# A change to a kernel

A Trainium2 kernel in Tile. Each change is traced through the code before it is run; then its result is given, and at the end why.

## The inputs

From the reference program:

~~~python
D_MODEL = 2048
BATCH = 1
SEQ = 256
DEPTH = 1
DEC_BATCH = 1
DEC_SEQ = 64
PAST_LEN = 128
CHUNK = 64
Q_BLOCK = 128
EPS = 1e-6
NEG = -1e30
N_BRANCH = 4
BRANCH_W = D_MODEL // 4
HEAD_D = 64
H_A = BRANCH_W // HEAD_D
H_B = BRANCH_W // HEAD_D
N_PREV_CHUNKS = 8
B_REACH = N_PREV_CHUNKS * CHUNK
REL_CLIP = 256
H_C = BRANCH_W // (2 * HEAD_D)
T5_BUCKETS = 32
T5_MAX_DIST = 512
H_D = BRANCH_W // HEAD_D
MLA_NOPE = 64
MLA_ROPE = 32
MLA_V = 64
Q_LORA = 3 * D_MODEL // 16
KV_LORA = D_MODEL // 16
ROPE_THETA = 10000.0
MLA_SCALE = (MLA_NOPE + MLA_ROPE) ** -0.5
IN_WIDTHS = (3 * BRANCH_W, 3 * BRANCH_W, 3 * BRANCH_W, Q_LORA + KV_LORA + MLA_ROPE,
             N_BRANCH * BRANCH_W, N_BRANCH * D_MODEL)
D_IN = sum(IN_WIDTHS)
SPLIT_POINTS = tuple(int(c) for c in np.cumsum(IN_WIDTHS)[:-1])
kernel_name = 'hybrid_streaming_encoder_step'
_first_inputs = setup_inputs
_narrow_inputs = setup_inputs
~~~

The reference program's inputs, by name, type and shape:

~~~text
x_prompt: float32 [1, 256, 2048]
x_sample: float32 [1, 64, 2048]
cache_sb_k: float32 [1, 1, 128, 8, 64]
cache_sb_v: float32 [1, 1, 128, 8, 64]
cache_band_k: float32 [1, 1, 128, 8, 64]
cache_band_v: float32 [1, 1, 128, 8, 64]
cache_diff_k: float32 [1, 1, 128, 4, 2, 64]
cache_diff_v: float32 [1, 1, 128, 4, 128]
cache_mla_ckv: float32 [1, 1, 128, 128]
cache_mla_krope: float32 [1, 1, 128, 32]
norm_pre: float32 [1, 2048]
norm_post: float32 [1, 2048]
w_in: float32 [1, 2048, 15392]
band_bias: float32 [1, 513, 8]
t5_table: float32 [32, 4]
diff_lambda: float32 [1, 4, 64]
diff_subln: float32 [1, 128]
mla_q_norm: float32 [1, 384]
mla_w_q_up: float32 [1, 384, 768]
mla_kv_norm: float32 [1, 128]
mla_w_kv_up: float32 [1, 128, 1024]
w_branch: float32 [1, 4, 512, 2048]
w_out: float32 [1, 2048, 2048]
~~~

## The kernel

This version passes the check below. Parts that the changes do not touch are left out, as marked.

~~~python
import math
from contextlib import ExitStack
import numpy as np
import concourse.bass as bass
import concourse.tile as tile
from concourse import mybir
from concourse._compat import with_exitstack
F32 = mybir.dt.float32
F32R = mybir.dt.float32r
AF = mybir.ActivationFunctionType
OP = mybir.AluOpType
AX = mybir.AxisListType
D = 2048
KC = D // 128
SP = 256
SS = 64
T = SP + SS
PAST = 128
EPS = 1e-6
NEG = -1e30
DIN = 15392
# ... lines 22 to 35 stand in the diff
    ce[:, C_MD:C_MD + 128] = i[:, None] < i[None, :]
    m = (i[:64, None] < i[None, :64]).astype(np.float32)
    ce[:64, C_MS:C_MS + 64] = m
    ce[:64, C_MS + 64:C_MS + 128] = m
    inv = np.float32(10000.0) ** (-np.arange(0, 32, 2, dtype=np.float32) / np.float32(32))
    pos = np.concatenate([np.arange(SP), PAST + np.arange(SS)]).astype(np.float32)
    ang = pos[None, :] * inv[:, None]
    cos, sin = np.cos(ang), np.sin(ang)
    for b in (0, 64):
        ce[b:b + 64, C_CS:C_CS + T] = np.concatenate([cos, cos, -sin, sin])
    rel = np.arange(384) - 255
    n = np.abs(rel)
    nf = np.maximum(n, 1).astype(np.float32)
    large = 8 + (np.log(nf / np.float32(8)) / np.float32(math.log(64.0)) * np.float32(8)).astype(np.int32)
    bucket = np.where(rel > 0, 16, 0) + np.where(n < 8, n, np.minimum(large, 15))
    ce[bucket, C_OH + np.arange(384)] = 1.0
    return cp, ce
@with_exitstack
def hybrid_streaming_kernel(ctx, tc, ins, outs):
    nc = tc.nc
    ctx.enter_context(tc.manual_schedule())
    PSUM = bass.MemoryType.PSUM
    def flat(ap, spec):
        return ap.rearrange(spec)
    x_p = flat(ins["x_prompt"], "b s d -> (b s) d")
    x_s = flat(ins["x_sample"], "b s d -> (b s) d")
# ... lines 62 to 64 left out
    w_qup = ins["w_qup"]
    w_kr = ins["w_kr"]
    w_kvup = flat(ins["mla_w_kv_up"], "l r e -> (l r) e")
    o_xp = flat(outs["xp"], "b s d -> (b s) d")
    o_xs = flat(outs["xs"], "b s d -> (b s) d")
    def rows(ap):
        names = "l b s" + "".join(" d%d" % i for i in range(len(ap.shape) - 3))
        tail = " ".join("d%d" % i for i in range(len(ap.shape) - 3))
        return ap.rearrange(f"{names} -> (l b s) ({tail})")
    O = {k: rows(v) for k, v in outs.items() if k not in ("xp", "xs")}
    CK = {"A": rows(ins["cache_sb_k"]), "B": rows(ins["cache_band_k"]), "C": rows(ins["cache_diff_k"])}
    CV = {"A": rows(ins["cache_sb_v"]), "B": rows(ins["cache_band_v"]), "C": rows(ins["cache_diff_v"])}
    c_ckv = rows(ins["cache_mla_ckv"])
    c_kr = rows(ins["cache_mla_krope"])
    OUTK = {"A": ("sb_k_p", "sb_k_s"), "B": ("band_k_p", "band_k_s"), "C": ("diff_k_p", "diff_k_s")}
    OUTV = {"A": ("sb_v_p", "sb_v_s"), "B": ("band_v_p", "band_v_s"), "C": ("diff_v_p", "diff_v_s")}
    cpool = ctx.enter_context(tc.tile_pool(name="cpool", bufs=1))
    wpool = ctx.enter_context(tc.tile_pool(name="wpool", bufs=1))
    xpool = ctx.enter_context(tc.tile_pool(name="xpool", bufs=1))
    sgpool = ctx.enter_context(tc.tile_pool(name="sgpool", bufs=1))
    dpool = ctx.enter_context(tc.tile_pool(name="dpool", bufs=1, space=bass.MemoryType.DRAM))
    psm = ctx.enter_context(tc.tile_pool(name="psm", bufs=2, space=PSUM))
    psa = ctx.enter_context(tc.tile_pool(name="psa", bufs=4, space=PSUM))
    def att():
        return psa.tile([128, 512], F32, name="att", tag="att", bufs=4)
# ... lines 90 to 113 stand in the diff
        r = rbc[rows, i:i + 1, cols]
        return r if n == 1 else r.to_broadcast([rows.stop - rows.start, n, w])
    def scaled(out, ps, n, i=0, rows=slice(0, 128), cols=slice(0, T)):
        nc.vector.tensor_tensor(out, ps, rb(n, i, rows, cols), op=OP.mult)
    NRAW, NHL = 4, 3
    units = []
    def std_unit(src, kn, cols, mm, post=None):
        units.append(dict(src=src, kn=kn, cols=cols, mm=mm, post=post))
    def emit_load(u):
        n = u["kn"] * u["cols"]
        raw = wpool.tile([128, 1024], F32, name="raw", tag="raw", bufs=NRAW)
        nc.sync.dma_start(raw[:, :n].rearrange("p (k c) -> p k c", k=u["kn"]),
                          u["src"].rearrange("(k p) c -> p k c", p=128))
        u["raw"] = raw
    def emit_split(u):
        n = u["kn"] * u["cols"]
        hi = wpool.tile([128, 1024], F32R, name="whi", tag="whi", bufs=NHL)
        raw = u["raw"][:, :n]
        if u.get("pack"):
            hl = hi.rearrange("p (k o c) -> p k o c", o=2, c=u["cols"])
            raw = raw.rearrange("p (k c) -> p k c", c=u["cols"])
            nc.scalar.activation(hl[:, :, 0, :], raw, AF.Copy)
# ... lines 136 to 145 left out
        nc.vector.tensor_tensor(l, raw, h.bitcast(F32), op=OP.subtract)
        u["hi"], u["lo"] = hi, lo
    def mm3(out, wh, wl, xh, xl, first, last):
        nc.tensor.matmul(out, wh, xh, start=first, stop=False)
        nc.tensor.matmul(out, wh, xl, start=False, stop=False)
        nc.tensor.matmul(out, wl, xh, start=False, stop=last)
    def group(wsrc, r0, c0, KN, xh, xl, post, x0=0, pers=4):
        box = {}
        def mk(j):
            def mm(u):
                if j == 0:
                    box["ps"] = psm.tile([128, 2, 512], F32, name="pm", tag="pm", bufs=2)
# ... lines 158 to 160 left out
                for kk in range(pers):
                    k = j * pers + kk
                    for m in range(2):
                        mm3(ps[:, m, :T], h[:, kk, m * 128:(m + 1) * 128], l[:, kk, m * 128:(m + 1) * 128],
                            xh()[:, x0 + k, :], xl()[:, x0 + k, :], k == 0, k == KN - 1)
            return mm
        for j in range(KN // pers):
            last = j == KN // pers - 1
            std_unit(wsrc[r0 + j * pers * 128:r0 + (j + 1) * pers * 128, c0:c0 + 256], pers, 256, mk(j),
                     (lambda: post(box["ps"])) if last else None)
    XH, XL = (lambda: xhi), (lambda: xlo)
# ... lines 172 to 184 stand in the diff
            except StopIteration:
                gens.remove(g)
    class Queue(list):
        def append(self, g):
            super().append([g, 0])
    light, heavy = Queue(), Queue()
    def defer(fn, n=2):
        later.append([slot[0] + n, fn])
    def run_background():
        for e in list(later):
            if e[0] <= slot[0]:
# ... lines 196 to 202 stand in the diff
        p1 = p1_ctx.enter_context(tc.tile_pool(name="p1", bufs=1))
# ... lines 204 to 210 stand in the diff
        R["tri"] = ce[:, C_TRI:C_TRI + 128]
        mdz = p1.tile([128, 256], F32, name="mdz")
        nc.gpsimd.memset(mdz, 0.0)
        nc.gpsimd.memset(mdz[0:64, 192:256], NEG)
# ... lines 215 to 217 left out
        nc.scalar.dma_start(sm[:, 0:3], ins["mla_q_norm"].rearrange("l (k p) -> p (l k)", p=128))
        nc.scalar.dma_start(sm[:, 3:4], ins["mla_kv_norm"].rearrange("l (k p) -> p (l k)", p=128))
        nc.scalar.dma_start(sm[:, 4:5], ins["diff_subln"].rearrange("l (k p) -> p (l k)", p=128))
        dl = ins["diff_lambda"].rearrange("l i d -> (l i d)")
# ... lines 222 to 226 left out
        nc.scalar.dma_start(tab[0:32, :], ins["t5_table"])
        R["tab"] = tab
        scr = dpool.tile([128, 12, 384], F32, name="scr")
        R["scr"] = scr
        bb = ins["bb"]
# ... lines 232 to 237 stand in the diff
        nc.vector.tensor_tensor(pr, lv[:, :, 0, :], lv[:, :, 1, :], op=OP.mult)
        nc.vector.tensor_reduce(sm[:, 8:10], pr, axis=AX.X, op=OP.add)
        nc.scalar.activation(sm[:, 10:12], sm[:, 8:10], AF.Exp)
        nc.vector.tensor_tensor(sm[:, 12:13], sm[:, 11:12], sm[:, 10:11], op=OP.subtract)
        nc.vector.tensor_scalar(sm[:, 13:14], sm[:, 12:13], -LAM_INIT, None, op0=OP.add)
        nc.vector.memset(sm[:, 14:15], 1.0)
        nc.vector.tensor_copy(sm[64:128, 14:15], sm[64:128, 13:14])
        nc.vector.tensor_scalar(sm[:, 15:16], sm[:, 4:5], 1.0 - LAM_INIT, None, op0=OP.mult)
        yield
        ps = att()
        nc.tensor.matmul(ps[0:4, :384], R["tab"], R["oh"], start=True, stop=True)
# ... lines 249 to 255 left out
    def toeplitz(dst, h, c0, n, r=128):
        s = R["scr"][0, h]
        nc.gpsimd.dma_start(dst, bass.AP(tensor=s.tensor, offset=s.offset + 127 + c0,
                                         ap=[[12 * 384 - 1, r], [1, n]]))
    def load_bias(heads):
        p1 = R["p1"]
# ... lines 262 to 272 left out
    def copy_on(i, out, in_):
        if i % 2 == 0:
            nc.vector.tensor_copy(out, in_)
        else:
            nc.scalar.activation(out, in_, AF.Copy)
# ... lines 278 to 294 left out
        for (blk, dst, src, kr) in (
                (0, (0, 256), 0, 128), (1, (128, 256), 256, 128)):
# ... lines 297 to 314 left out
    def gate_post(n, m0):
        def post(ps):
            s = R["p1"].tile([128, 2, T], F32, name="sg1", tag="sg1", bufs=1)
            scaled(s, ps[:, :, :T], 2)
            fresh = not done.get(("o", n, m0)) and not done.get(("o", n, m0 + 1))
            if fresh:
                nc.scalar.activation(gate[:, n, m0:m0 + 2, :], s, AF.Silu)
            else:
                nc.scalar.activation(s, s, AF.Silu)
            for i in range(2):
                m = m0 + i
                if done.get(("o", n, m)):
                    nc.vector.tensor_tensor(gate[:, n, m, :], gate[:, n, m, :], s[:, i, :], op=OP.mult)
                elif not fresh:
                    nc.vector.tensor_copy(gate[:, n, m, :], s[:, i, :])
                done[("g", n, m)] = True
        return post
    def transposes_pt(z):
        p1 = R["p1"]
        zt = p1.tile([128, 1024], F32, name="zt", tag="t1", bufs=2)
        for j in range(2):
            tp = att()
            for b in range(3):
                nc.tensor.transpose(tp[:, b * 128:(b + 1) * 128], z[:, j * 384 + b * 128:j * 384 + (b + 1) * 128], ident)
            copy_on(j, zt[:, j * 384:(j + 1) * 384], tp[:, :384])
        tp = att()
        nc.tensor.transpose(tp[:, 0:128], z[:, 832:960], ident)
        nc.tensor.transpose(tp[:, 128:256], z[:, 768:896], ident)
        copy_on(1, zt[:, 768:1024], tp[:, 0:256])
# ... lines 344 to 353 stand in the diff
        z = p1.tile([128, 1024], F32, name="z", tag="t0", bufs=2)
        mx = p1.tile([128, 16], F32, name="mx", tag="mx", bufs=4)
        st = p1.tile([128, 16], F32, name="st", tag="st", bufs=4)
        S = [att(), att()]
        SSp = att()
        if kind == "D":
# ... lines 360 to 366 left out
            scale = MLA_SCALE
        else:
# ... lines 369 to 373 left out
            scale = 1.0
        softmax_front(S, SSp, bias, bsamp, scale, z, mx, st)
        yield 1
        rs = st[:, 8:13]
        nc.vector.reciprocal(rs, st[:, 0:5])
# ... lines 379 to 397 left out
        tp = att()
# ... lines 399 to 401 left out
        tp = att()
# ... lines 403 to 414 left out
        nc.vector.tensor_tensor(oc[:, 0, 256:320], oc[:, 0, 256:320], o[:, 320:384], op=OP.add)
        nc.scalar.activation(oc[:, 1, :], oc[:, 0, :], AF.Square)
        yield 2
        ps = att()
        nc.tensor.matmul(ps[:, :T], ones, oc[:, 1, :], start=True, stop=True)
        rnorm(oc[:, 2, :], ps[:, :T], 128)
        yield
        nc.vector.scalar_tensor_tensor(oc[:, 0, :], oc[:, 0, :], sm[:, 15:16], oc[:, 2, :], op0=OP.mult, op1=OP.mult)
        put(n, 2 * hf + p, oc[:, 0, :])
    def rnorm(dst, ss, n):
        nc.scalar.activation(dst, ss, AF.Sqrt, bias=eps, scale=1.0 / n)
        nc.vector.reciprocal(dst, dst)
    def attn_stick(n, hf, p, q, k, v):
        p1 = R["p1"]
        t0 = p1.tile([128, 1024], F32, name="a0", tag="t0", bufs=2)
        t1 = p1.tile([128, 1024], F32, name="a1", tag="t1", bufs=2)
        t2 = p1.tile([128, 1024], F32, name="a2", tag="t2", bufs=2)
        S = [att(), att(), att()]
# ... lines 433 to 435 left out
                             start=True, stop=True)
        nc.tensor.matmul(S[2][:, 0:128], k[:, p, 320:448], qblk(q, p), start=True, stop=True)
        nc.tensor.matmul(S[2][:, 128:256], k[:, p, 256:384], qblk(q, p), start=True, stop=True)
        rg = ((0, 384), (384, 768), (768, 1024))
# ... lines 440 to 446 stand in the diff
        nc.vector.tensor_tensor(t2, t2, t0, op=OP.add)
        nc.vector.tensor_tensor(t1, t1, t0, op=OP.subtract)
        def mask(t):
            d = t[:, 0:768].rearrange("p (j b c) -> p j b c", j=2, b=3)[:, :, 0:3:2, :]
            md = R["ce"][:, C_MD:C_MD + 128].rearrange("p (j b c) -> p j b c", j=1, b=1).to_broadcast([128, 2, 2, 128])
            nc.vector.tensor_tensor(d, d, md, op=OP.mult)
            nc.vector.tensor_tensor(t[:, 896:1024], t[:, 896:1024], R["ce"][:, C_MS:C_MS + 128], op=OP.mult)
        mask(t2)
        yield 2
        L = [att(), att(), att()]
        tri = R["tri"]
        for j in range(2):
            a = j * 384
            nc.tensor.matmul(L[j][:, 0:256], tri, t2[:, a:a + 256], start=True, stop=False)
            nc.tensor.matmul(L[j][:, 128:256], ones, t2[:, a + 256:a + 384], start=False, stop=True)
            nc.tensor.matmul(L[j][:, 256:384], tri, t2[:, a + 256:a + 384], start=True, stop=True)
        nc.tensor.matmul(L[2][:, 0:128], tri, t2[:, 768:896], start=True, stop=False)
        nc.tensor.matmul(L[2][:, 0:128], ones, t2[:, 896:1024], start=False, stop=True)
        nc.tensor.matmul(L[2][:, 128:256], tri, t2[:, 896:1024], start=True, stop=True)
# ... lines 466 to 468 left out
        yield
        mask(t1)
        yield 2
        pv64(t1, v, p * 128, n, 2 * hf + p, False)
    def half_branch(kind, n, hf, col):
        H = {}
        def post_q(ps):
# ... lines 476 to 480 left out
            scaled(q[0:64, :, 0:320], ps[0:64, :, :T], 2, 1, h0)
            scaled(q[64:128, :, 384:640], ps[64:128, :, 0:256], 2, 1, h1, slice(0, 256))
            scaled(q[64:128, :, 320:384], ps[64:128, :, 256:320], 2, 1, h1, slice(256, 320))
            H["q"] = q
            kp = p1.tile([128, 256], F32, name="kp", tag="kp", bufs=2)
            nc.gpsimd.dma_start(kp, CK[kind][:, hf * 256:hf * 256 + 256])
            H["kp"] = kp
        def post_k(ps):
            p1 = R["p1"]
            k = p1.tile([128, 2, 448], F32, name="k", tag="k", bufs=5)
            H["k"] = k
            scaled(k[:, :, 0:320], ps[:, :, :T], 2)
# ... lines 493 to 507 stand in the diff
                r0 = 64 if kind == "B" else 0
                nc.sync.dma_start(O[OUTK[kind][1]][r0:r0 + 64, c0:c0 + 256], kst[0:64, 2, :])
            defer(store)
            yield
            tp = att()
            for p in range(2):
                nc.tensor.transpose(tp[:, p * 128:(p + 1) * 128], H["kp"][:, p * 128:(p + 1) * 128], ident)
            nc.scalar.activation(k[:, :, 320:448], tp[:, 0:256].rearrange("p (a c) -> p a c", a=2), AF.Copy)
# ... lines 516 to 522 stand in the diff
            nc.gpsimd.dma_start(v[:, 2, :], CV[kind][:, hf * 256:hf * 256 + 256])
# ... lines 524 to 537 stand in the diff
                r0 = 64 if kind == "B" else 0
                nc.sync.dma_start(O[OUTV[kind][1]][r0:r0 + 64, c0:c0 + 256], v[0:64, 3, :])
            defer(store)
            for p in range(2):
                if kind == "A":
                    heavy.append(attn_stick(n, hf, p, H["q"], H["k"], v))
                elif kind == "B":
# ... lines 545 to 553 stand in the diff
        M["qd"] = p1.tile([128, 3, T], F32, name="qd", tag="t0", bufs=2)
        M["kvd"] = p1.tile([128, 3, T], F32, name="kvd", tag="t1", bufs=2)
        scaled(M["kvd"][:, 0:1, :], ps[:, 1:2, :T], 1)
        scaled(M["qd"][:, 2:3, :], ps[:, 0:1, :T], 1)
        nc.scalar.activation(M["kvd"][:, 1, :], M["kvd"][:, 0, :], AF.Square)
        cs = p1.tile([128, 160], F32, name="ckvst", tag="lvst")
        nc.gpsimd.dma_start(cs[:, 0:128], c_ckv)
        nc.gpsimd.dma_start(cs[:, 128:160], c_kr)
        M["cs"] = cs
        M["kr"] = sgpool.tile([96, 448], F32, name="kr", tag="sg", bufs=4)
        light.append(kv_norm())
    def kv_norm():
        p1 = R["p1"]
        yield 2
        kvd = M["kvd"]
        ps = att()
        nc.tensor.matmul(ps[:, :T], ones, kvd[:, 1, :], start=True, stop=True)
        rnorm(kvd[:, 2, :], ps[:, :T], 128)
        nc.vector.scalar_tensor_tensor(kvd[:, 0, :], kvd[:, 0, :], R["sm"][:, 3:4], kvd[:, 2, :], op0=OP.mult, op1=OP.mult)
        M["ch"] = sgpool.tile([128, 448], F32R, name="ch", tag="sg", bufs=4)
        M["cl"] = sgpool.tile([128, 448], F32R, name="cl", tag="sg", bufs=4)
        nc.scalar.activation(M["ch"][:, 0:T], kvd[:, 0, :], AF.Copy)
        nc.vector.tensor_tensor(M["cl"][:, 0:T], kvd[:, 0, :], M["ch"][:, 0:T].bitcast(F32), op=OP.subtract)
        yield
        tp = att()
        nc.tensor.transpose(tp[:, 0:128], M["cs"][:, 0:128], ident)
        nc.tensor.transpose(tp[0:32, 128:256], M["cs"][:, 128:160], ident)
# ... lines 581 to 583 left out
        nc.vector.tensor_tensor(M["cl"][:, T:448], pc, M["ch"][:, T:448].bitcast(F32), op=OP.subtract)
        nc.vector.tensor_copy(M["kr"][64:96, T:448], tp[0:32, 128:256])
        yield
        tp = att()
# ... lines 588 to 597 left out
    def post_d0(ps):
        p1 = R["p1"]
        qd = M["qd"]
        scaled(qd[:, 0:2, :], ps[:, :, :T], 2)
        sq = p1.tile([128, 3, T], F32, name="sq", tag="t2", bufs=2)
# ... lines 603 to 605 left out
    def q_norm():
        p1 = R["p1"]
        yield 2
        qd, sq = M["qd"], M["sq"]
        ps = att()
# ... lines 611 to 614 left out
        M["qh"] = p1.tile([128, 3, T], F32R, name="qh", tag="t1", bufs=2)
        M["ql"] = p1.tile([128, 3, T], F32R, name="ql", tag="t2", bufs=2)
# ... lines 617 to 620 left out
        nc.vector.tensor_tensor(M["ql"], qd, M["qh"].bitcast(F32), op=OP.subtract)
    def krope_units():
        box = {}
        def mk(j):
            def mm(u):
                if j == 0:
                    box["ps"] = psm.tile([128, 2, 512], F32, name="pm", tag="pm", bufs=2)
# ... lines 628 to 633 left out
            return mm
        def post():
            p1, ps, ce, kr = R["p1"], box["ps"], R["ce"], M["kr"]
            ka = p1.tile([96, 2, T], F32, name="ka", tag="rt", bufs=1)
            nc.scalar.activation(ka[0:64, 0, :], ps[64:128, 0, :T], AF.Copy)
            nc.vector.tensor_tensor(ka[0:64, 0, :], ka[0:64, 0, :], ps[0:64, 0, :T], op=OP.add)
            nc.vector.tensor_tensor(ka[0:64, 0, :], ka[0:64, 0, :], rbc[0:64, 0, :], op=OP.mult)
            nc.vector.tensor_tensor(kr[64:96, 0:T], ka[0:32, 0, :], ce[0:32, C_CS:C_CS + T], op=OP.mult)
            nc.vector.tensor_tensor(ka[64:96, 1, :], ka[32:64, 0, :], ce[32:64, C_CS:C_CS + T], op=OP.mult)
            nc.vector.tensor_tensor(kr[64:96, 0:T], kr[64:96, 0:T], ka[64:96, 1, :], op=OP.add)
            light.append(prep())
        def prep():
# ... lines 646 to 652 stand in the diff
            ks = p1.tile([128, 3, 32], F32, name="krst", tag="krst")
            nc.vector.tensor_copy(ks[:, 0:2, :], tp[:, 0:64].rearrange("p (a c) -> p a c", a=2))
            nc.vector.tensor_copy(ks[0:64, 2, :], tp[0:64, 64:96])
            def store():
                nc.sync.dma_start(O["krope_p"].rearrange("(t p) c -> p t c", p=128), ks[:, 0:2, :])
                nc.sync.dma_start(O["krope_s"], ks[0:64, 2, :])
            defer(store)
# ... lines 660 to 692 stand in the diff
            h = u["hi"][:, :768].rearrange("p (k c) -> p k c", c=256)
            l = u["lo"][:, :768].rearrange("p (k c) -> p k c", c=256)
            ps = psm.tile([128, 2, 512], F32, name="pm", tag="pm", bufs=2)
            box["ps"] = ps
            for j in range(2):
                for k in range(3):
                    mm3(ps[:, j, :T], h[:, k, j * 128:(j + 1) * 128], l[:, k, j * 128:(j + 1) * 128],
                        M["qh"][:, k, :], M["ql"][:, k, :], k == 0, k == 2)
        def post():
            p1, ps, ce = R["p1"], box["ps"], R["ce"]
            if p % 2 == 0:
                M["q"] = p1.tile([96, 4, T], F32, name="qm", tag="q", bufs=3)
            q = M["q"]
            i = 2 * (p % 2)
            c = ce[64:96, C_CS:C_CS + T].rearrange("p (o c) -> p o c", o=1).to_broadcast([32, 2, T])
            s = ce[96:128, C_CS:C_CS + T].rearrange("p (o c) -> p o c", o=1).to_broadcast([32, 2, T])
            t = p1.tile([96, 2, T], F32, name="rt", tag="rt", bufs=1)
            nc.scalar.activation(q[0:64, i:i + 2, :], ps[0:64, :, :T], AF.Copy)
# ... lines 711 to 740 stand in the diff
    SG = {}
    def merge_post(n):
        def post(ps):
            s = sgpool.tile([128, 2, T], F32, name="sg", tag="sg", bufs=4)
            scaled(s, ps[:, :, :T], 2)
            nc.scalar.activation(s, s, AF.Sigmoid)
            SG[n] = s
        return post
    def open_phase2():
        while light or heavy or later:
            slot[0] += 1
# ... lines 752 to 754 left out
        P2["ghi"] = pool.tile([128, 16, T], F32R, name="ghi")
        P2["glo"] = pool.tile([128, 16, T], F32R, name="glo")
        P2["yhi"] = pool.tile([128, 16, T], F32R, name="yhi")
        P2["ylo"] = pool.tile([128, 16, T], F32R, name="ylo")
        P2["pool"] = pool
    def split_gated(n):
        def fn():
            g = gate[:, n]
            h, l = P2["ghi"][:, 4 * n:4 * n + 4, :], P2["glo"][:, 4 * n:4 * n + 4, :]
            for m in range(4):
                nc.scalar.activation(h[:, m], g[:, m], AF.Copy)
                nc.vector.tensor_tensor(l[:, m], g[:, m], h[:, m].bitcast(F32), op=OP.subtract)
        return fn
    def branch_post(i, n, dp):
        def post(ps):
            pool = P2["pool"]
            if i == 0:
                P2["acc"] = pool.tile([128, 2, T], F32, name="acc", tag="acc", bufs=2)
                nc.vector.tensor_tensor(P2["acc"], ps[:, :, :T], SG[n], op=OP.mult)
                return
            acc = P2["acc"]
            t = pool.tile([128, 2, T], F32, name="yt", tag="yt", bufs=2)
            nc.vector.tensor_tensor(t, ps[:, :, :T], SG[n], op=OP.mult)
            nc.vector.tensor_tensor(acc, acc, t, op=OP.add)
            if i == 3:
                yh, yl = P2["yhi"][:, 2 * dp:2 * dp + 2, :], P2["ylo"][:, 2 * dp:2 * dp + 2, :]
                nc.scalar.activation(yh, acc, AF.Copy)
                nc.vector.tensor_tensor(yl, acc, yh.bitcast(F32), op=OP.subtract)
        return post
    GH, GL = (lambda: P2["ghi"]), (lambda: P2["glo"])
    order = (3, 0, 1, 2)
    pre = {}
    for dp in range(8):
        def branch(i, n):
            group(w_br, n * 512, dp * 256, 4, GH, GL, branch_post(i, n, dp), x0=4 * n)
        if dp == 0:
            for n in order:
                win(COL_M + n * D, merge_post(n))
            base = len(units) - 4
            for i in range(4):
                pre[base + i] = ([open_phase2] if i == 0 else []) + [split_gated(order[i])]
            for i, n in enumerate(order):
                branch(i, n)
        else:
            for i, n in enumerate(order):
                win(COL_M + n * D + dp * 256, merge_post(n))
                branch(i, n)
    E = {}
# ... lines 803 to 814 stand in the diff
            yg = sgpool.tile([128, 2, T], F32, name="yg", tag="sg", bufs=4)
# ... lines 816 to 834 stand in the diff
                    yield
                    tr()
                light.append(gen())
        return post
    YH, YL = (lambda: P2["yhi"]), (lambda: P2["ylo"])
# ... lines 840 to 848 stand in the diff
        for k in range(4 * c, 4 * c + 4):
            tp = att()
            for t, n in TN:
                nc.tensor.transpose(tp[:, t * 128:t * 128 + n], xt[:n, t, k * 128:(k + 1) * 128], ident[:n, :n])
            nc.scalar.activation(xhi[:, k, :], tp[:, :T], AF.Copy, scale=npre[:, k:k + 1])
            nc.vector.scalar_tensor_tensor(xlo[:, k, :], tp[:, :T], npre[:, k:k + 1], xhi[:, k, :].bitcast(F32),
                                           op0=OP.mult, op1=OP.subtract)
    def x_stats():
        nc.scalar.activation(junk, xt[:, 0, :], AF.Square, accum_out=rstat[:, 0:1])
        nc.vector.scalar_tensor_tensor(junk[0:64], xt[0:64, 2, :], 1.0, xt[0:64, 2, :], op0=OP.mult, op1=OP.mult,
                                       accum_out=rstat[0:64, 2:3])
        nc.scalar.activation(junk, xt[:, 1, :], AF.Square, accum_out=rstat[:, 1:2])
        nc.scalar.activation(rstat[:, 3:5], rstat[:, 0:2], AF.Sqrt, bias=eps, scale=1.0 / D)
        nc.scalar.activation(rstat[0:64, 5:6], rstat[0:64, 2:3], AF.Sqrt, bias=eps[0:64], scale=1.0 / D)
        nc.vector.reciprocal(rstat[:, 3:5], rstat[:, 3:5])
        nc.vector.reciprocal(rstat[0:64, 5:6], rstat[0:64, 5:6])
    def x_rbc():
        tp = att()
        for t, n in TN:
            nc.tensor.transpose(tp[:, t * 128:t * 128 + n], rstat[:n, 3 + t:4 + t].to_broadcast([n, 128]), ident[:n, :n])
        nc.scalar.activation(rbc[:, 0, :], tp[:, :T], AF.Copy)
        nc.vector.tensor_scalar(rbc[:, 1, :], tp[:, :T], 0.125, None, op0=OP.mult)
        ppool_ctx.close()
        open_phase1()
        light.append(setup_small())
        nc.scalar.dma_start(O["band_k_s"][0:64, :], CK["B"][64:128, :])
# ... lines 875 to 881 stand in the diff
    for i, u in enumerate(units):
        slot[0] = i
        if i + NRAW - 1 < len(units):
            emit_load(units[i + NRAW - 1])
        for fn in pre.get(i, ()):
            fn()
        if i + AHEAD < len(units):
            emit_split(units[i + AHEAD])
        if i in before:
            before[i]()
# ... lines 892 to 918 stand in the diff
        "diff_lambda", "diff_subln", "mla_q_norm", "mla_kv_norm", "mla_w_kv_up", "w_branch", "w_out"]
_OUTS = [("xp", (1, SP, D)), ("xs", (1, SS, D)),
         ("sb_k_p", (1, 1, SP, 8, 64)), ("sb_v_p", (1, 1, SP, 8, 64)),
# ... lines 922 to 928 left out
def kernel(**inputs):
# ... lines 930 to 932 left out
    arrays = {n: np.ascontiguousarray(inputs[n]) for n in _INS}
    arrays["bb"] = np.ascontiguousarray(np.asarray(inputs["band_bias"])[0, 511:127:-1, :].T)
    wq = np.asarray(inputs["mla_w_q_up"])[0].reshape(384, 8, 96)
    arrays["w_qup"] = np.ascontiguousarray(np.concatenate([wq, wq[:, :, 80:96], wq[:, :, 64:80]], axis=2)).reshape(384, 1024)
    kr = np.asarray(inputs["w_in"])[0, :, COL_D + 512:COL_D + 544]
    arrays["w_kr"] = np.ascontiguousarray(np.concatenate([kr, kr[:, 16:32], kr[:, 0:16]], axis=1))
    arrays["cp"], arrays["ce"] = make_consts()
    feed, ins, outs = {}, {}, {}
    for n, a in arrays.items():
        feed[f"in_{n}"] = a
        ins[n] = nc.dram_tensor(f"in_{n}", a.shape, mybir.dt.from_np(a.dtype), kind="ExternalInput").ap()
    for n, s in _OUTS:
        outs[n] = nc.dram_tensor(f"out_{n}", s, F32, kind="ExternalOutput").ap()
# ... lines 946 to 949 left out
~~~

## The check

Each version is built for the chip and then run in the instruction-level simulator with its race detector on. The run must end, and the outputs must be finite and agree with the reference within bounds. A version can fail by a data race, a semaphore race, a deadlock, NaN or inf, wrong values, a read of memory that it has not written, or a refusal by the build. The simulator fills memory that was never written with NaN and refuses most reads of bytes that still belong to an earlier tile. Tile gives a tile its slot at its first write; tiles of one tag take their slots in the order in which the code first writes them, while other ready work may be reordered; a deadlock over slots is found when the kernel is built.

## Change 1, to the kernel above

~~~diff
--- before.py
+++ after.py
@@ -22,14 +22,12 @@
 COL_A, COL_B, COL_C, COL_D, COL_G, COL_M = 0, 1536, 3072, 4608, 5152, 7200
 MLA_SCALE = 96.0 ** -0.5
 LAM_INIT = 0.8 - 0.6 * math.exp(-0.0)
-C_ID, C_ONE = 0, 128
-NCP = 256
+NCP = 128
 C_TRI, C_MD, C_MS, C_CS, C_OH = 0, 128, 256, 384, 704
 NCE = 1088
 def make_consts():
     cp = np.zeros((128, NCP), np.float32)
-    cp[:, C_ID:C_ID + 128] = np.eye(128)
-    cp[:, C_ONE:C_ONE + 128] = 1.0
+    cp[:, 0:128] = np.eye(128)
     ce = np.zeros((128, NCE), np.float32)
     i = np.arange(128)
     ce[:, C_TRI:C_TRI + 128] = i[:, None] > i[None, :]
@@ -90,24 +88,25 @@
     ppool_ctx = ExitStack()
     ppool = ppool_ctx.enter_context(tc.tile_pool(name="ppool", bufs=1))
     xt = ppool.tile([128, 3, D], F32, name="xt")
-    for c in range(4):
+    ident = cpool.tile([128, NCP], F32, name="ident")
+    npre = cpool.tile([128, KC], F32, name="npre")
+    nc.sync.dma_start(ident, ins["cp"])
+    def load_x(c):
         cs = slice(c * 512, (c + 1) * 512)
-        nc.scalar.dma_start(xt[:, 0:2, cs], x_p[:, cs].rearrange("(t p) d -> p t d", p=128))
-        nc.scalar.dma_start(xt[0:64, 2, cs], x_s[:, cs])
-        if c == 0:
-            cst = cpool.tile([128, NCP], F32, name="cst")
-            nc.scalar.dma_start(cst, ins["cp"])
-            npre = cpool.tile([128, KC], F32, name="npre")
-            nc.scalar.dma_start(npre, ins["norm_pre"].rearrange("l (k p) -> p (l k)", p=128))
+        nc.sync.dma_start(xt[:, 0:2, cs], x_p[:, cs].rearrange("(t p) d -> p t d", p=128))
+        nc.sync.dma_start(xt[0:64, 2, cs], x_s[:, cs])
+    load_x(0)
+    nc.scalar.dma_start(npre, ins["norm_pre"].rearrange("l (k p) -> p (l k)", p=128))
     npost = cpool.tile([128, KC], F32, name="npost")
     nc.scalar.dma_start(npost, ins["norm_post"].rearrange("l (k p) -> p (l k)", p=128))
     eps = cpool.tile([128, 1], F32, name="eps")
     nc.gpsimd.memset(eps, EPS)
-    ident = cst[:, C_ID:C_ID + 128]
-    ones = cst[:, C_ONE:C_ONE + 128]
+    ones = cpool.tile([128, 128], F32, name="ones")
+    nc.gpsimd.memset(ones, 1.0)
     xhi = xpool.tile([128, KC, T], F32R, name="xhi", tag="xhi")
     xlo = xpool.tile([128, KC, T], F32R, name="xlo", tag="xlo")
     gate = xpool.tile([128, 4, 4, T], F32, name="gate", tag="gate")
+    rstat = cpool.tile([128, 8], F32, name="rstat")
     rbc = cpool.tile([128, 2, T], F32, name="rbc")
     def rb(n, i=0, rows=slice(0, 128), cols=slice(0, T)):
         w = cols.stop - cols.start
@@ -172,13 +171,14 @@
     def win(c0, post):
         group(w_in, 0, c0, KC, XH, XL, post)
     later = []
-    MAXH = 2
+    MAXH, STEPS = 2, 1
     slot = [0]
-    def step(gens, lim=None):
-        act = gens if lim is None else gens[:lim]
-        for g in list(act):
-            if g[1] > slot[0]:
+    def step(gens, active=None, steps=None):
+        n = 0
+        for g in list(gens if active is None else gens[:active]):
+            if g[1] > slot[0] or (steps and n == steps):
                 continue
+            n += 1
             try:
                 w = next(g[0])
                 g[1] = slot[0] + (w or 1)
@@ -196,7 +196,7 @@
                 later.remove(e)
                 e[1]()
         step(light)
-        step(heavy, MAXH)
+        step(heavy, MAXH, STEPS)
     R = {}
     p1_ctx = ExitStack()
     def open_phase1():
@@ -204,7 +204,7 @@
         R["p1"] = p1
         ce = p1.tile([128, C_OH], F32, name="ce")
         nc.scalar.dma_start(ce, ins["ce"][:, 0:C_OH])
-        oh = p1.tile([128, 384], F32, name="oh", tag="t2", bufs=2)
+        oh = p1.tile([128, 384], F32, name="oh", tag="sg1", bufs=1)
         nc.scalar.dma_start(oh, ins["ce"][:, C_OH:NCE])
         R["oh"] = oh
         R["ce"] = ce
@@ -232,6 +232,7 @@
         nc.scalar.dma_start(scr[:, 0:8, :], bass.AP(tensor=bb.tensor, offset=bb.offset,
                                                     ap=[[0, 128], [384, 8], [1, 384]]))
     def setup_small():
+        yield 6
         sm, p1 = R["sm"], R["p1"]
         lv = R["lv"].rearrange("p (a b d) -> p a b d", a=2, b=2)
         pr = p1.tile([128, 2, 64], F32, name="lvp", tag="lvp")
@@ -344,10 +345,11 @@
         return zt
     def attn_softmax(kind, n, hf, p, q, k, v, bias_heads=None):
         p1 = R["p1"]
+        if kind == "D":
+            yield 2
         if bias_heads is not None:
             bp, bsamp = load_bias(bias_heads)
             bias = [bp[:, 0], bp[:, 1 if len(bias_heads) > 1 else 0]]
-            yield
         else:
             bias = [R["mdz"]] * 2
             bsamp = R["mdz"][:, 0:192]
@@ -440,7 +442,7 @@
         for s, (a, b) in zip(S, rg):
             nc.scalar.activation(t0[:, a:b], s[:, :b - a], AF.Abs)
             nc.vector.tensor_scalar(t1[:, a:b], s[:, :b - a], 0.0, None, op0=OP.min)
-            nc.vector.tensor_scalar(t2[:, a:b], s[:, :b - a], 0.0, None, op0=OP.max)
+            nc.scalar.activation(t2[:, a:b], s[:, :b - a], AF.Relu)
         nc.scalar.activation(t0, t0, AF.Exp, scale=-1.0)
         nc.scalar.activation(t0, t0, AF.Ln, bias=1.0)
         yield
@@ -493,15 +495,18 @@
             light.append(k_prep())
         def k_prep():
             p1, k = R["p1"], H["k"]
-            yield
+            yield 2
             kst = p1.tile([128, 3, 256], F32, name="kst", tag="kst", bufs=1)
+            tp = att()
+            for b in range(2):
+                for p in range(2):
+                    nc.tensor.transpose(tp[:, b * 256 + p * 128:b * 256 + p * 128 + 128], k[:, p, b * 128:(b + 1) * 128],
+                                        ident)
+            ts = att()
             for p in range(2):
-                tp = att()
-                for b in range(2):
-                    nc.tensor.transpose(tp[:, b * 128:(b + 1) * 128], k[:, p, b * 128:(b + 1) * 128], ident)
-                nc.tensor.transpose(tp[0:64, 256:384], k[:, p, 256:320], ident)
-                nc.vector.tensor_copy(kst[:, 0:2, p * 128:(p + 1) * 128], tp[:, 0:256].rearrange("p (a c) -> p a c", a=2))
-                nc.vector.tensor_copy(kst[0:64, 2, p * 128:(p + 1) * 128], tp[0:64, 256:384])
+                nc.tensor.transpose(ts[0:64, p * 128:(p + 1) * 128], k[:, p, 256:320], ident)
+            nc.vector.tensor_copy(kst[:, 0:2, :], tp.rearrange("p (a c) -> p a c", a=2))
+            nc.scalar.activation(kst[0:64, 2, :], ts[0:64, 0:256], AF.Copy)
             c0 = hf * 256
             def store():
                 nc.sync.dma_start(O[OUTK[kind][0]][:, c0:c0 + 256].rearrange("(t p) c -> p t c", p=128), kst[:, 0:2, :])
@@ -516,7 +521,7 @@
         def post_v(ps):
             p1 = R["p1"]
             vt = p1.tile([128, 2, T], F32, name="vt", tag="vt", bufs=1)
-            scaled(vt, ps[:, :, :T], 2)
+            nc.scalar.activation(vt, ps[:, :, :T], AF.Copy)
             v = p1.tile([128, 4, 256], F32, name="v", tag="v", bufs=3)
             H["v"] = v
             nc.gpsimd.memset(v[64:128, 3, :], 0.0)
@@ -524,14 +529,18 @@
             light.append(v_prep(vt))
         def v_prep(vt):
             v = H["v"]
-            yield
+            yield 2
+            tp = att()
+            for b in range(2):
+                for p in range(2):
+                    nc.tensor.transpose(tp[:, b * 256 + p * 128:b * 256 + p * 128 + 128], vt[:, p, b * 128:(b + 1) * 128],
+                                        ident)
+            ts = att()
             for p in range(2):
-                tp = att()
-                for b in range(2):
-                    nc.tensor.transpose(tp[:, b * 128:(b + 1) * 128], vt[:, p, b * 128:(b + 1) * 128], ident)
-                nc.tensor.transpose(tp[0:64, 256:384], vt[:, p, 256:320], ident)
-                nc.vector.tensor_copy(v[:, 0:2, p * 128:(p + 1) * 128], tp[:, 0:256].rearrange("p (a c) -> p a c", a=2))
-                nc.vector.tensor_copy(v[0:64, 3, p * 128:(p + 1) * 128], tp[0:64, 256:384])
+                nc.tensor.transpose(ts[0:64, p * 128:(p + 1) * 128], vt[:, p, 256:320], ident)
+            for b in range(2):
+                nc.scalar.activation(v[:, b, :], tp[:, b * 256:(b + 1) * 256], AF.Copy, scale=rstat[:, 3 + b:4 + b])
+            nc.scalar.activation(v[0:64, 3, :], ts[0:64, 0:256], AF.Copy, scale=rstat[0:64, 5:6])
             c0 = hf * 256
             def store():
                 nc.sync.dma_start(O[OUTV[kind][0]][:, c0:c0 + 256].rearrange("(t p) c -> p t c", p=128), v[:, 0:2, :])
@@ -545,9 +554,8 @@
                     heavy.append(attn_softmax("B", n, hf, p, H["q"], H["k"], v, [4 * hf + 2 * p, 4 * hf + 2 * p + 1]))
                 else:
                     heavy.append(attn_softmax("C", n, hf, p, H["q"], H["k"], v, [8 + 2 * hf + p]))
-        win(col + hf * 256, post_q)
-        win(col + 512 + hf * 256, post_k)
-        win(col + 1024 + hf * 256, post_v)
+        return [lambda: win(col + hf * 256, post_q), lambda: win(col + 512 + hf * 256, post_k),
+                lambda: win(col + 1024 + hf * 256, post_v)]
     M = {}
     def post_d1(ps):
         p1 = R["p1"]
@@ -646,7 +654,7 @@
             p1 = R["p1"]
             yield 2
             tp = att()
-            idn = cst[64:96, C_ID + 64:C_ID + 96]
+            idn = ident[64:96, 64:96]
             for b in range(2):
                 nc.tensor.transpose(tp[:, b * 32:(b + 1) * 32], M["kr"][64:96, b * 128:(b + 1) * 128], idn)
             nc.tensor.transpose(tp[0:64, 64:96], M["kr"][64:96, 256:320], idn)
@@ -660,33 +668,35 @@
         for j in range(2):
             units.append(dict(src=w_kr[j * 1024:(j + 1) * 1024, :], kn=8, cols=64, mm=mk(j),
                               post=post if j == 1 else None, pack=True))
-    def kv_unit():
+    def kv_unit(hf):
         def mm(u):
             p1 = R["p1"]
             h, l = u["hi"], u["lo"]
             ch, cl = M["ch"], M["cl"]
-            M["k"] = []
-            for p in range(0, 4, 2):
-                ps = psm.tile([128, 2, 512], F32, name="pm", tag="pm", bufs=2)
-                for i in range(2):
-                    a = (p + i) * 128
-                    mm3(ps[:, i, :448], h[:, a:a + 128], l[:, a:a + 128], ch, cl, True, True)
-                for i in range(2):
-                    k = p1.tile([96, 2, 448], F32, name="kd", tag="k", bufs=5)
-                    M["k"].append(k)
-                    nc.vector.tensor_copy(k[0:64, 0, :], ps[0:64, i, :448])
-                    nc.scalar.activation(k[0:64, 1, :], ps[64:128, i, :448], AF.Copy)
-                    nc.gpsimd.tensor_copy(k[64:96],
-                                          M["kr"][64:96].rearrange("p (o c) -> p o c", o=1).to_broadcast([32, 2, 448]))
-            M["v"] = [p1.tile([128, 4, 256], F32, name="v", tag="v", bufs=3) for _ in range(2)]
-            for v in M["v"]:
-                nc.gpsimd.memset(v[64:128, 3, :], 0.0)
-            for t, (a, n, blk) in enumerate(((0, 128, 0), (128, 128, 1), (256, 64, 3), (320, 128, 2))):
-                ps = att()
-                mm3(ps[:n, :], ch[:, a:a + n], cl[:, a:a + n], h[:, 512:], l[:, 512:], True, True)
-                for i in range(2):
-                    copy_on(i + t, M["v"][i][:n, blk, :], ps[:n, i * 256:(i + 1) * 256])
-        units.append(dict(src=w_kvup, kn=1, cols=1024, mm=mm, post=None, perm=True))
+            ps = psm.tile([128, 2, 512], F32, name="pm", tag="pm", bufs=2)
+            for i in range(2):
+                a = i * 128
+                mm3(ps[:, i, :448], h[:, a:a + 128], l[:, a:a + 128], ch, cl, True, True)
+            v = p1.tile([128, 4, 256], F32, name="v", tag="v", bufs=3)
+            M["v", hf] = v
+            nc.gpsimd.memset(v[64:128, 3, :], 0.0)
+            pv = [att(), att()]
+            TT = ((0, 128, 0), (128, 128, 1), (320, 128, 2), (256, 64, 3))
+            for t, (a, n, blk) in enumerate(TT):
+                mm3(pv[t // 2][:n, (t % 2) * 256:(t % 2) * 256 + 256], ch[:, a:a + n], cl[:, a:a + n], h[:, 256:512],
+                    l[:, 256:512], True, True)
+            nc.scalar.activation(v[:, 0:2, :], pv[0].rearrange("p (a c) -> p a c", a=2), AF.Copy)
+            for i in range(2):
+                k = p1.tile([96, 2, 448], F32, name="kd", tag="k", bufs=5)
+                M["k", 2 * hf + i] = k
+                nc.vector.tensor_copy(k[0:64, 0, :], ps[0:64, i, :448])
+                nc.scalar.activation(k[0:64, 1, :], ps[64:128, i, :448], AF.Copy)
+            nc.vector.tensor_copy(v[:, 2, :], pv[1][:, 0:256])
+            nc.vector.tensor_copy(v[0:64, 3, :], pv[1][0:64, 256:512])
+            for i in range(2):
+                nc.vector.tensor_copy(M["k", 2 * hf + i][64:96],
+                                      M["kr"][64:96].rearrange("p (o c) -> p o c", o=1).to_broadcast([32, 2, 448]))
+        units.append(dict(src=w_kvup[:, hf * 512:(hf + 1) * 512], kn=1, cols=512, mm=mm, post=None, perm=True))
     def q_unit(p):
         box = {}
         def mm(u):
@@ -711,30 +721,39 @@
             nc.vector.tensor_tensor(q[64:96, i:i + 2, :], ps[64:96, :, :T], c, op=OP.mult)
             nc.vector.tensor_tensor(t[64:96], ps[96:128, :, :T], s, op=OP.mult)
             nc.vector.tensor_tensor(q[64:96, i:i + 2, :], q[64:96, i:i + 2, :], t[64:96], op=OP.add)
-            heavy.append(attn_softmax("D", 3, p // 2, p % 2, q, M["k"][p], M["v"][p // 2]))
+            heavy.append(attn_softmax("D", 3, p // 2, p % 2, q, M["k", p], M["v", p // 2]))
         units.append(dict(src=w_qup[:, p * 256:(p + 1) * 256], kn=3, cols=256, mm=mm, post=post))
     win(COL_D + 256, post_d1)
     win(COL_D, post_d0)
     krope_units()
-    nA = len(units)
-    half_branch("A", 0, 0, COL_A)
-    tail = units[nA + 6:]
-    del units[nA + 6:]
-    kv_unit()
-    for p in range(4):
-        q_unit(p)
-    units.extend(tail)
-    half_branch("A", 0, 1, COL_A)
-    for hf in range(2):
-        half_branch("B", 1, hf, COL_B)
-    for n in (3, 0):
-        for m in range(2):
-            win(COL_G + n * 512 + m * 256, gate_post(n, 2 * m))
-    for hf in range(2):
-        half_branch("C", 2, hf, COL_C)
-    for n in (1, 2):
-        for m in range(2):
-            win(COL_G + n * 512 + m * 256, gate_post(n, 2 * m))
+    def gates(n, m):
+        win(COL_G + n * 512 + m * 256, gate_post(n, 2 * m))
+    aq, ak, av = half_branch("A", 0, 0, COL_A)
+    aq()
+    kv_unit(0)
+    ak()
+    kv_unit(1)
+    q_unit(0)
+    av()
+    q_unit(1)
+    gates(3, 0)
+    q_unit(2)
+    gates(3, 1)
+    q_unit(3)
+    for f in half_branch("A", 0, 1, COL_A) + half_branch("B", 1, 0, COL_B):
+        f()
+    gates(0, 0)
+    for f in half_branch("B", 1, 1, COL_B):
+        f()
+    gates(0, 1)
+    for f in half_branch("C", 2, 0, COL_C):
+        f()
+    gates(1, 0)
+    for f in half_branch("C", 2, 1, COL_C):
+        f()
+    gates(1, 1)
+    for m in range(2):
+        gates(2, m)
     n_phase1 = len(units)
     P2 = {}
     p2_ctx = ExitStack()
@@ -803,12 +822,14 @@
     def open_phase3():
         ytp = xpool.tile([128, 2, D], F32, name="ytp", tag="xhi")
         xrp = xpool.tile([128, 2, D], F32, name="xrp", tag="xlo")
-        gs = xpool.tile([64, 2, D], F32, name="gs", tag="gate")
-        E["y"] = [ytp[:, 0], ytp[:, 1], gs[:, 0]]
-        E["x"] = [xrp[:, 0], xrp[:, 1], gs[:, 1]]
+        gs = xpool.tile([128, 2, 1024], F32, name="gs", tag="gate")
+        E["y"], E["ys"] = ytp, gs[:, 0]
+        E["x"], E["xs"] = xrp, gs[:, 1]
         nc.sync.dma_start(xrp, x_p.rearrange("(t p) d -> p t d", p=128))
-        nc.sync.dma_start(gs[:, 1], x_s)
-        E["acc"] = P2["pool"].tile([128, 2, T], F32, name="sacc", tag="sacc")
+        for h in range(2):
+            nc.sync.dma_start(gs[64 * h:64 * h + 64, 1], x_s[:, h * 1024:(h + 1) * 1024])
+        E["acc"] = P2["pool"].tile([128, T], F32, name="sacc", tag="sacc")
+        E["fin"] = P2["pool"].tile([128, 8], F32, name="fin", tag="fin")
     def out_post(g):
         def post(ps):
             pool = P2["pool"]
@@ -816,19 +837,26 @@
             sq = pool.tile([128, 2, T], F32, name="ysq", tag="yt", bufs=2)
             for i in range(2):
                 nc.vector.tensor_scalar(yg[:, i, :], ps[:, i, :T], npost[:, 2 * g + i:2 * g + i + 1], None, op0=OP.mult)
+            nc.scalar.activation(sq, ps[:, :, :T], AF.Square)
             if g == 0:
-                nc.scalar.activation(E["acc"], ps[:, :, :T], AF.Square)
+                nc.vector.tensor_tensor(E["acc"], sq[:, 0, :], sq[:, 1, :], op=OP.add)
             else:
-                nc.scalar.activation(sq, ps[:, :, :T], AF.Square)
-                nc.vector.tensor_tensor(E["acc"], E["acc"], sq, op=OP.add)
+                for i in range(2):
+                    nc.vector.tensor_tensor(E["acc"], E["acc"], sq[:, i, :], op=OP.add)
+            if g == 6:
+                nc.scalar.activation(E["fin"][:, 6:7], eps, AF.Sqrt)
             def tr():
+                e = 2 * g
+                for t in range(2):
+                    tp = att()
+                    for i in range(2):
+                        nc.tensor.transpose(tp[:, i * 128:(i + 1) * 128], yg[:, i, t * 128:(t + 1) * 128], ident)
+                    nc.scalar.activation(E["y"][:, t, e * 128:(e + 2) * 128], tp[:, 0:256], AF.Copy)
+                tp = att()
                 for i in range(2):
-                    e = 2 * g + i
-                    for t in range(3):
-                        n = 128 if t < 2 else 64
-                        tp = att()
-                        nc.tensor.transpose(tp[:n, 0:128], yg[:, i, t * 128:t * 128 + n], ident)
-                        copy_on(t, E["y"][t][:, e * 128:(e + 1) * 128], tp[:n, 0:128])
+                    nc.tensor.transpose(tp[0:64, i * 128:(i + 1) * 128], yg[:, i, 256:320], ident)
+                r, c = (0, e) if e < 8 else (64, e - 8)
+                nc.scalar.activation(E["ys"][r:r + 64, c * 128:(c + 2) * 128], tp[0:64, 0:256], AF.Copy)
             E["tr"] = tr
             if g < 7:
                 def gen():
@@ -840,9 +868,12 @@
     pre[len(units)] = [open_phase3]
     for g in range(8):
         group(w_out, 0, g * 256, KC, YH, YL, out_post(g))
-    for i in range(NRAW - 1):
-        emit_load(units[i])
-    rstat = cpool.tile([128, 8], F32, name="rstat")
+    emit_load(units[0])
+    load_x(1)
+    emit_load(units[1])
+    load_x(2)
+    load_x(3)
+    emit_load(units[2])
     junk = ppool.tile([128, D], F32, name="junk")
     TN = ((0, 128), (1, 128), (2, 64))
     def x_chunk(c):
@@ -875,7 +906,8 @@
         nc.scalar.dma_start(O["band_v_s"][0:64, :], CV["B"][64:128, :])
     x_chunk(0)
     before = {0: lambda: x_chunk(1), 1: lambda: x_chunk(2), 2: lambda: x_chunk(3), 3: x_stats}
-    after = {3: x_rbc}
+    after = {5: x_rbc}
+    late_post = {3: 5}
     AHEAD = 2
     for i in range(AHEAD):
         emit_split(units[i])
@@ -892,27 +924,33 @@
         u["mm"](u)
         if i in after:
             after[i]()
-        if u["post"]:
+        if u["post"] and i not in late_post:
             u["post"]()
+        for j, at in late_post.items():
+            if at == i:
+                units[j]["post"]()
         run_background()
     E["tr"]()
-    fin = P2["pool"].tile([128, 8], F32, name="fin")
-    sqa = E["acc"]
-    nc.vector.tensor_tensor(sqa[:, 0, :], sqa[:, 0, :], sqa[:, 1, :], op=OP.add)
-    for t in range(3):
-        n = 128 if t < 2 else 64
-        ps = att()
-        nc.tensor.matmul(ps[:n, 0:2], sqa[:, 0, t * 128:t * 128 + n], ones[:, 0:2], start=True, stop=True)
-        nc.scalar.activation(fin[:n, t:t + 1], ps[:n, 0:1], AF.Sqrt, bias=eps[:n], scale=1.0 / D)
-        nc.vector.reciprocal(fin[:n, t:t + 1], fin[:n, t:t + 1])
-    for t in range(3):
-        n = 128 if t < 2 else 64
-        dst = o_xp[t * 128:(t + 1) * 128, :] if t < 2 else o_xs
+    fin, acc = E["fin"], E["acc"]
+    ps = att()
+    for t in range(2):
+        nc.tensor.matmul(ps[:, 2 * t:2 * t + 2], acc[:, t * 128:(t + 1) * 128], ones[:, 0:2], start=True, stop=True)
+    for h in range(2):
+        nc.tensor.matmul(ps[64 * h:64 * h + 64, 4:6], acc[:, 256:320], ones[:, 0:2], start=True, stop=True)
+    nc.scalar.activation(fin[:, 0:6], ps[:, 0:6], AF.Sqrt, bias=eps, scale=1.0 / D)
+    nc.vector.reciprocal(fin[:, 0:6], fin[:, 0:6])
+    for t in range(2):
         for c in range(2):
             a, b = c * 1024, (c + 1) * 1024
-            y, xr = E["y"][t][:n, a:b], E["x"][t][:n, a:b]
-            nc.vector.scalar_tensor_tensor(y, y, fin[:n, t:t + 1], xr, op0=OP.mult, op1=OP.add)
-            nc.sync.dma_start(dst[:, a:b], y)
+            y = E["y"][:, t, a:b]
+            nc.vector.scalar_tensor_tensor(y, y, fin[:, 2 * t:2 * t + 1], E["x"][:, t, a:b], op0=OP.mult, op1=OP.add)
+            nc.sync.dma_start(o_xp[t * 128:(t + 1) * 128, a:b], y)
+    for c in range(2):
+        a, b = c * 512, (c + 1) * 512
+        y = E["ys"][:, a:b]
+        nc.vector.scalar_tensor_tensor(y, y, fin[:, 4:5], E["xs"][:, a:b], op0=OP.mult, op1=OP.add)
+        for h in range(2):
+            nc.sync.dma_start(o_xs[:, h * 1024 + a:h * 1024 + b], y[64 * h:64 * h + 64])
     p2_ctx.close()
 _INS = ["x_prompt", "x_sample", "cache_sb_k", "cache_sb_v", "cache_band_k", "cache_band_v", "cache_diff_k",
         "cache_diff_v", "cache_mla_ckv", "cache_mla_krope", "norm_pre", "norm_post", "w_in", "t5_table",
~~~

### Trace

**Step 1. Hunks.**
1. `cp` shrinks to the identity, NCP 128.
2. New tiles `ident`, `ones`; `load_x` on sync; `rstat` moves up.
3. `step` limits heavy generators to one advance per slot.
4. `oh` moves from tag t2 (bufs 2) to sg1 (bufs 1).
5. `setup_small` gains `yield 6`.
6. `attn_softmax`: `yield 2` for D, a yield after `load_bias` removed.
7. `attn_stick`: max becomes ScalarE Relu.
8. `k_prep`, `post_v`, `v_prep`: two att tiles, v scaled later by `rstat`.
9. `half_branch` returns three lambdas.
10. `idn` from `ident`.
11. `kv_unit(hf)`: `w_kvup[:, hf*512:(hf+1)*512]`, cols 512, `perm=True`; tags pm, att, k, v.
12. New unit order.
13. Phase 3: `gs` [128,2,1024], `acc` [128,T], `fin`; `out_post`, `tr`, tail.
14. Loads interleaved; `x_rbc` after unit 5, post of unit 3 at 5.

**Step 2. Prologue.** `ident` is written by DMA, `ones` by a GpSimd memset in SBUF, both before use. Order: load 0, x1, load 1, x2, x3, load 2, all before `x_chunk(0)`. `raw` has 4 slots and three loads are outstanding. `rstat` columns 3:5 (128 rows) and 5 (64 rows) are written in `x_stats` at unit 3. Every first read has a writer.

**Step 3. Unit numbers.** `win` gives 16/4 = 4 units. d1 0-3, d0 4-7, krope 8-9, aq 10-13, kv0 14, ak 15-18, kv1 19, q0 20, av 21-24, q1 25, gate 26-29, q2 30, gate 31-34, q3 35, A1 36-47, B0 48-59.
Slot 5: mm(5), `x_rbc`, unit 5 has no post, then `units[3]["post"]()` = `post_d1`. Is `rbc` and `R["p1"]` ready? `x_rbc` runs under `after` just above. pm: group d1 holds slot one until 5, d0 holds slot two from 4 to 7, krope asks at 8. Two slots suffice.

**Step 4. Light generators.** `setup_small` first steps at 5, resumes at 11, matmul on `R["oh"]` at 12. `kv_norm` steps at 5, resumes at 7 and reads `R["sm"][:, 3:4]`, which a DMA in `open_phase1` writes, not `setup_small`. `ch`/`cl` columns 0:T at 7, T:448 at 8; kv0 reads at 14. `q_norm` from 7 resumes at 9; q0 reads `qh` at 20. `kr` is complete at slot 9. `oh` in sg1: last printed read at 12, next sg1 tile in `gate_post` at 29, so the single slot is free by then. sm 13:16 is written at 11, read by branch C far later.

**Step 5. kv_unit layout.** Does `perm` follow `cols=512`? The perm branch of `emit_split` (lines 136 to 145) is left out. The printed reads are `h[:, 0:256]` for k and `h[:, 256:512]` for v, matching 4 heads × 64 each inside n = 512. `w_kvup` has 8 heads × 128 columns, so half hf holds heads 4hf..4hf+3, and `M["k", 2*hf+i]`, `M["v", hf]` agree with `p // 2`.

**Step 6. kv_unit PSUM.** `pv[0]` gets groups at columns 0:256 then 256:512 in one bank. The Trainium skill, PSUM — Partial Sum Buffer, says a `first_mm` clears bits over the bank but not data, and warns against two groups open at once. Each `mm3(..., True, True)` finishes three matmuls before the next starts, so the groups are sequential. `pv[1]`: columns 0:256 on 128 rows (a=320, blk 2), 256:512 on 64 rows (blk 3). Reads `pv[1][:, 0:256]` and `pv[1][0:64, 256:512]` stay inside the written part. `v[64:128, 3]` is memset. The ScalarE and VectorE reads of one `ps` bank stand in one tile, whose accesses Tile orders. The `kr` broadcast copy on VectorE has one SBUF input starting at 64.

**Step 7. Tags t1, t2 with D attention.** `qh` (t1) and `ql` (t2) stay live until q3's matmuls at 35. That leaves one slot of each from 20 to 35. Could two generators need them at once? Heavy at one step per slot:
- D0 appended at 20: yields 2; front at 22; then 23 onward. Its middle lines are left out; `zt` takes t1 and is read by the generator's own later steps.
- A0 p0, p1 are appended when `v_prep` resumes at 26 (step at 24, `yield 2`). D1 is appended at 25. Queue: D0, D1, A0, A1.
- `attn_stick` writes t0, t1, t2 in its first step and holds t1 until its last, 6 slots or so later.
A stick writing t1 while D1's `zt` is written but its PV matmuls are not yet issued would wait: the S att tiles stay held, VectorE blocks. D1's front is at about 27-28, its transposes about 29-30, PV about 31-32. D0 ends near 26-27, which makes A0 active at about 27. `step` advances the first ready one: when D1 waits (first step at 25 or later, ready two slots on), A0 starts. A0 then takes the one free t1 and t2.

**Step 8. Following it.** A0 holds t1 until `pv64(t1, ...)` in its last step: steps at s, s+1 (`yield 2`), s+3, s+4 (`yield 2`), s+6, delayed whenever D1 is ready. D1 has priority: front, reciprocal, then `transposes_pt`, whose `zt` needs t1, within about 3-4 slots of its front. With s at 27 or later, A0 frees t1 no earlier than 33; `qh` frees at 35. D1's `zt` copy would come near 30 and wait for a release by PE instructions later in the code. Under `manual_schedule` with in-order queues, A0's `mask(t1)` on VectorE would stand behind the blocked copy: a cycle. However, D's body between lines 379 and 414 is left out, so whether D calls `transposes_pt`, and at which slot, is not printed; D0's end slot is likewise unprinted. If D0 runs until 27 and D1 transposes first, the order still overlaps A0 with D1. Ready work may be reordered, which can let A0's remaining steps run ahead of the blocked copy; A0 depends on nothing from D1 except att slots, of which D1's transposes hold up to three while A0's `L` needs three of four. The deadlock is possible, not shown.

**Step 9. Tags k, v, q.** k (5): kd0, kd1 at 14, Ak at 18, kd2, kd3 at 19; the sixth at 43 needs kd0, freed near 22. v (3): 14, 19, 24; next at 47, D0/D1 done. q (3): Aq 13, qm 20, qm 30, next at 39 needs A0 fronts done. All fit.

**Step 10. k_prep, v_prep.** `tp` column b·256+p·128 gives token block b, feature p: matches `kst[:, b, p*128:]`. After transposition tokens lie on partitions, so `rstat[:, 3+b]` is the per-token scale formerly taken from `rbc[:, 0]`. Sample rows use `rstat[0:64, 5:6]`. Relu equals max with 0, and the Trainium skill, ScalarE: Activation LUTs, lists relu as filler in every set.

**Step 11. Phase 3.** `acc` sums both halves of `sq`. g=0: e=0, `ys[0:64, 0:256]`; g=4: e=8, `ys[64:128, 0:256]`; g=7: `ys[64:128, 768:1024]`. Rows 64:128 hold features 1024+, as does `gs[64:128, 1]`. Tail: `ps` columns 0:4 on 128 rows, 4:6 on rows 0:64 and 64:128, all of `ps[:, 0:6]` written. `fin[:, 2t]` and `fin[:, 4]` are the right columns. The stores tile `o_xs` fully. `fin[:, 6:7]` is never read.

**Step 12. Weighing.** No printed line gives a certain fault. The riskiest place is t1/t2 with one free slot between 20 and 35 (Step 8), a possible slot deadlock resting on unprinted lines; next is the perm layout. The riskiest printed access, `h[:, 256:512]`, lies within n = 512 from `cols=512`. The forecast is a pass, narrowly, with deadlock second.

Verdict before the run: it passes the check (chance of passing: 52 in 100).

### Result

The version deadlocked.

~~~text
DeadlockException: Deadlock detected!
Tile v_2132 (needed by I-2133, InstMemset from kernel.py::527) is waiting for a slot of tag 'v' (without tag= or offset=, a tile's tag is its name) of pool 'p1' (bufs=3); all of that tag's slots are held by v_1152, v_762, v_925.
Tile zt_1463 (needed by I-1473, InstActivation from kernel.py::278) is waiting for a slot of tag 't1' of pool 'p1' (bufs=2); all of that tag's slots are held by a1_1410, qh_617.
Tile raw_1601 (needed by I-1602, InstDMACopy from kernel.py::124) is waiting for a slot of tag 'raw' (without tag= or offset=, a tile's tag is its name) of pool 'wpool' (bufs=4); all of that tag's slots are held by raw_1432, raw_1478, raw_1512, raw_1552.
If the tiles on a line above must be live at the same time, raise bufs= for their tag or give some of them another tag.
  line 984, in kernel: with tile.TileContext(nc) as tc:
~~~

## Trying a fix

Step 8 found it: `zt_1463` wants tag 't1', whose two slots hold `a1_1410`, the stick's `t1`, and `qh_617`, live until `q_unit(3)`. The `v` and `raw` lines are likely later work stopped behind it. The repair must end `qh` and `ql` before D transposes.

~~~diff
--- before.py
+++ after.py
@@ -735,10 +735,10 @@
     kv_unit(1)
     q_unit(0)
+    q_unit(1)
+    q_unit(2)
+    q_unit(3)
     av()
-    q_unit(1)
     gates(3, 0)
-    q_unit(2)
     gates(3, 1)
-    q_unit(3)
     for f in half_branch("A", 0, 1, COL_A) + half_branch("B", 1, 0, COL_B):
         f()
~~~

The q units now run at 20 to 23. D0 enters at 20, does its front at 22 and resumes at 23, after `q_unit(3)` has issued the last reads of `qh` and `ql`; A0 arrives only at 29. Two active generators then have two slots per tag. No space is added. Units from 36 on keep their numbers. The risk is a later slot cycle or a wrong value that the deadlock hid, since the left-out generator lines fix the later overlaps. Chance of passing: 71 in 100.

The patched version passed the check.

The run confirms that the cycle goes once the four q units stand together before `av()`; it does not show which generator owned `zt_1463`, and the patched version was not run on a chip. The patch cures the fault for the check by ending `qh` before any stick or D transpose is issued. It gives up the interleaving of the q units with `av` and the gates of branch 3. That D's transposes stand only after the resume at 23 rests on left-out lines. A separate tag for `qh` and `ql` is another place (not run), but only if space is freed for it elsewhere in SBUF, so the "must" of the try is too strict.

## Why change 1 failed

Tag t1 has `bufs=2`, and the change makes three of its tiles live at once. The rule comes from the message: a tile waits until a holder of its tag is released. Here each holder's release is written behind the blocked copy.

In the passing kernel the four `q_unit` calls ran as units 17 to 20, before the v group (23 to 26) queued any stick.

On a chip. The build stops while the instructions are being ordered, so no program exists and nothing reaches a chip.

The trace in hindsight. Steps 7 and 8 found the three tiles and the cycle. Step 8 then let it go: "Ready work may be reordered, which can let A0's remaining steps run ahead of the blocked copy". The message refutes this: the stick's tile still holds its slot, so the stick did not run to its end. Step 8 also named only `att` slots as what A0 could lack: no tile of `att` is reported waiting, and each `L` tile takes its slot only at its first write. The escape through `qh` was not tested against the splits still to come. The waiting copy in the message is an `InstActivation`, so it stands on ScalarE, where Steps 7 and 8 name only VectorE. Step 12 wrote "No printed line gives a certain fault" and ranked the deadlock second.

No step visited the next pair: two sticks active together would also need two t1 slots if both started before unit 35 (not run).

Step 9's "next at 39 needs A0 fronts done" is false: any free slot of the tag serves, and the tile from 20 is used only by D0 and D1, whatever A0 does. The unit numbers of Step 3 recount correctly. The `perm` layout is the same in the patched version and is no fault.

To carry over. When a reorder lengthens a tile's life across interleaved generators, count per tag the slots left against the number of generators that may be active, for every pairing. A waiting tile whose holders are released only by later code must be taken as a possible deadlock until those releases are shown free of the blocked tile's slots and engines.
